# A change to a kernel

A Trainium2 kernel in raw Bass. Each change is traced through the code before it is run; then its result is given, and at the end why.

## The inputs

From the reference program:

~~~python
D_MODEL = 1024
BATCH = 1
SEQ = 256
DEPTH = 2
N_MIXERS = 2
N_SSM_LAYERS = (DEPTH + 1) // 2
N_ATTN_LAYERS = DEPTH // 2
SSM_WIDTH = D_MODEL
SSM_GROUP = 16
SSM_GROUPS = SSM_WIDTH // SSM_GROUP
SSM_STATE = 64
DT_MIN = 1e-3
DT_MAX = 1e-1
HEAD_DIM = 128
N_HEADS = D_MODEL // HEAD_DIM
ATTN_WIDTH = N_HEADS * HEAD_DIM
ROT_DIM = HEAD_DIM // 4
ROPE_THETA = 500000.0
MOBA_BLOCK = 256
MOBA_TOPK = 3
Q_CHUNK = 128
NORM_EPS = 1e-6
MLA_HEADS = 8
MLA_NOPE = 64
MLA_ROPE = 32
MLA_V = 64
MLA_Q_RANK = 256
MLA_KV_RANK = 128
Q_BLOCK = 128
CONV_CH = 512
CONV_WIDTH = 31
RET_HEADS = 4
RET_DK = 128
RET_DV = 256
RET_CHUNK = 128
FFN_HIDDEN = -(-8 * D_MODEL // (3 * 256)) * 256
N_BRANCH = 3
ROPE_BASE = 10000.0
EPS = 1e-6
IN_SPLITS = (MLA_Q_RANK, MLA_KV_RANK, MLA_ROPE, 2 * CONV_CH,
             RET_HEADS * RET_DK, RET_HEADS * RET_DK, RET_HEADS * RET_DV, RET_HEADS * RET_DV,
             N_BRANCH * D_MODEL)
_drawn_inputs = setup_inputs
def setup_inputs(seed=0):
    out = dict(first_inputs(seed))
    for name, value in second_inputs(seed + 1).items():
        if name != "x":
            out[name + "_2"] = value
    return out
def setup_inputs(seed=0):
    import zlib
    import numpy as np
    out = dict(_drawn_inputs(seed))
    spreads = {}
    factors = {'norm_g': 3.538,
     'ssm_a_re': 43.493,
     'ssm_b_glu': 8.0,
     'attn_q_gain': 8.0,
     'attn_k_gain': 8.0,
     'ln_ffn_post_2': 16.783,
     'mla_q_norm_2': 21.819,
     'mla_kv_norm_2': 8.0,
     'conv_ln_g_2': 22.512,
     'conv_ln_b_2': 23.856,
     'ret_gn_g_2': 27.552,
     'ln_mix_post_2': 8.0,
     'ln_ffn_pre_2': 3.658,
     'conv_b_dw_2': 8.0,
     'ret_decay_logits_2': 29.72}
    for name, (base, spread) in spreads.items():
        noise = np.random.default_rng([zlib.crc32(name.encode()), seed]).standard_normal(out[name].shape)
        drawn = base * np.exp(spread * noise) if base else spread * noise
        out[name] = __import__('jax').numpy.asarray(drawn.astype(out[name].dtype))
    for name, factor in factors.items():
        out[name] = (out[name] * factor).astype(out[name].dtype)
    return out
~~~

## The kernel

This version passes the check below. Parts that the changes do not touch are left out, as marked.

~~~python
import math
from contextlib import ExitStack
import numpy as np
import concourse.bass as bass
from concourse import mybir
F32 = mybir.dt.float32
F32R = mybir.dt.float32r
I32 = mybir.dt.int32
ALU = mybir.AluOpType
ACT = mybir.ActivationFunctionType
AX = mybir.AxisListType.X
P = 128
SEQ = 256
TT = SEQ // P
D = 1024
DT = D // P
EPS = 1e-6
GROUPS, GROUP, STATE = 64, 16, 64
SUB = 8
NSUB = SEQ // SUB
Q = GROUPS // 2
PARTS = 4
PQ = Q // PARTS
PCOLS = D // PARTS
JB = P // NSUB
GB = GROUPS // PARTS // JB
# ... lines 27 to 32 left out
CONV, TAPS = 512, 31
PAD = TAPS // 2
RH, RDK, RDV = 4, 128, 256
# ... lines 36 to 38 left out
R = 4
SLOT = 1024
WHOLE = 16
# ... lines 42 to 44 left out
        slots = [(k, min(2, ktiles - k)) for k in range(0, ktiles, 2)]
# ... lines 46 to 65 left out
    slot, off, table, slots = 0, 0, {}, []
    for c, (name, width, parts) in enumerate(chunks):
        table[name] = dict(index=c, width=width, first=slot, n=len(parts))
# ... lines 69 to 78 left out
C_ID, C_MASK = 0, 128
# ... lines 80 to 85 left out
N_CONST = C_INVM + ROPE // 2
# ... lines 87 to 108 left out
PI_IN = 3.1415925
# ... lines 110 to 113 left out
        self.n += 1
        return 1
# ... lines 116 to 122 stand in the diff
    ctx = ExitStack()
    with ctx:
        def sb(name, shape, dt=F32, scope=None):
            return (scope or ctx).enter_context(nc.sbuf_tensor(name, shape, dt))
        def sem(name):
            return ctx.enter_context(nc.semaphore(name))
        raw = sb("weights_raw", [P, R, SLOT])
        with ExitStack() as s0:
            c_alt = sb("c_mats_alt", [P, 4, PQ, SUB * GROUP], F32, s0)
            f0 = sb("hn_F", [P, DT, SEQ], F32, s0)
            bcq = sb("ssm_by_pair", [P, 4, Q, GROUP], F32, s0)
        w_hi = sb("weights_hi", [P, R, SLOT], F32R)
        w_lo = sb("weights_lo", [P, R, SLOT], F32R)
        const = sb("consts", [P, N_CONST])
        ident = const[:, C_ID:C_ID + P]
        xT = sb("x_T", [P, TT, D])
        hT = sb("h_T", [P, TT, D])
        gains = sb("gains", [P, 2, D])
        junk = sb("junk", [P, D])
        stat = sb("stat", [P, 256])
        minus_half = sb("minus_half", [P, 16])
# ... lines 144 to 150 left out
            toep = sb("toeplitz", [P, 2, SUB, PCOLS], F32, s0)
        f_hi = sb("act_F_hi", [P, DT, SEQ], F32R)
        f_lo = sb("act_F_lo", [P, DT, SEQ], F32R)
# ... lines 154 to 156 left out
            ab = sb("ssm_ab", [P, 2, Q], F32, s1)
            pdt = sb("ssm_dt", [P, Q], F32, s1)
            par = sb("ssm_par", [P, 20, Q], F32, s1)
            pw = sb("powers", [P, 2, SUB + 1, Q], F32, s1)
# ... lines 161 to 164 left out
            b_mat = sb("b_mats", [P, 2, PQ, SUB * GROUP], F32, s1)
            c_mat = sb("c_mats", [P, 4, PQ, SUB * GROUP], F32, s1)
# ... lines 167 to 174 left out
            taps_sb = sb("taps", [P, 2 * P], F32, s1)
# ... lines 176 to 241 left out
        mixed_bank = [ctx.enter_context(nc.psum_tensor(f"mixed{i}", [P, 512], F32)) for i in range(2)]
        consts_in, ssm_in = sem("consts_in"), sem("ssm_in")
        x_in4 = [sem(f"x_in{k}") for k in range(DT // 2)]
        dt_in, places_in = sem("dt_in"), sem("places_in")
        col_rows_in, cols_turned, cols_copied = sem("col_rows_in"), sem("cols_turned"), sem("cols_copied")
        d_pattern_made = sem("d_pattern_made")
        pairs_ordered = sem("pairs_ordered")
        minus_powers_made = sem("minus_powers_made")
# ... lines 250 to 255 stand in the diff
        lo_made = sem("weights_lo_made")
        slot_used = sem("slots_used")
# ... lines 258 to 260 left out
        mixed = sem("mixed_ready")
        dt_exp = sem("dt_exp")
        norm_sums = sem("norm_sums")
        norm_roots = sem("norm_roots")
        rows_normed = sem("rows_normed")
        ssm_rates = sem("ssm_rates")
        ssm_mag = sem("ssm_mag")
# ... lines 268 to 270 left out
        sines = sem("sines")
        turn_base = sem("turn_base")
# ... lines 273 to 276 left out
        b_mats_made = sem("b_mats_made")
# ... lines 278 to 293 left out
        gelu_made = sem("gelu_made")
# ... lines 295 to 365 left out
        ssm_mats_in = sem("ssm_mats_in")
# ... lines 367 to 372 left out
        dve_steps = sem("dve_steps")
        pool_steps = sem("pool_steps")
# ... lines 375 to 377 left out
        mix_at, turn_at = {}, {}
        stat_cols = {}
        def stats_of(name, n):
            if name not in stat_cols:
                stat_cols[name] = (sum(k for _, k in stat_cols.values()), n)
            a = stat_cols[name][0]
            return stat[:, a:a + n]
# ... lines 385 to 416 left out
        def gain_row(eng, name):
            n = gain_no[name]
# ... lines 419 to 425 stand in the diff
                while state[0] < min(n, NS):
                    make(state[0])
                    state[0] += 1
# ... lines 429 to 435 stand in the diff
        def _(pe):
            pos = 0
            acc_user = [None, None]
            mix_user = [None, None]
            def whole_slot(s, par, first, last):
                pe.wait_ge(raw_in[pos % R], 16 * (pos // R + 1))
# ... lines 442 to 482 left out
            def run(n):
                nonlocal pos
                for _ in range(n):
                    s = slots[pos]
# ... lines 487 to 493 stand in the diff
                    else:
                        pe.wait_ge(lo_made, pos + 1 - WHOLE)
# ... lines 496 to 510 left out
                    i.then_inc(slot_used, 1)
                    acc_user[par] = s["chunk"]
                    pos += 1
            def mix(name, who, value):
                n = len(mix_at)
                mix_at[name] = (n, pos)
                if mix_user[n % 2]:
# ... lines 518 to 524 stand in the diff
                    nonlocal fed
                    while fed < upto:
                        fed += 1
# ... lines 528 to 535 stand in the diff
                        wait_turned(n - 1)
                    for t in range(TT):
                        who, value = ready(t, k)
                        pe.wait_ge(who, value)
                        for kk in range(min(2, ktiles - k)):
# ... lines 541 to 547 stand in the diff
                wait_turned(len(turn_at))
            def tiles_of(tensor):
                return lambda t, k: tensor[:, t, k * P:(k + 1) * P]
            pe.wait_ge(consts_in, 16)
# ... lines 552 to 566 stand in the diff
                for n in range(2):
                    a = n * P + (SUB - 1) * GROUP
                    i = pe.matmul(b[:, a:a + GROUP], ident, d_pat[:, 2 * qd + n, :], start=False, stop=True, skip_group_check=True)
                i.then_inc(mixed, 1)
                turned_b(qd, 0)
            def turned_b(qd, n):
# ... lines 573 to 576 left out
                i.then_inc(mixed, 1)
            def turned_taps_and_b(qd):
                pe.wait_ge(taps_out, qd + 1)
                b = mix(f"ssm{qd}.taps_T", taps_copied, qd + 1)
                for n in range(2):
                    i = pe.transpose(b[:, n * P:(n + 1) * P], taps_sb[:, n * P:(n + 1) * P], ident)
# ... lines 583 to 594 stand in the diff
                    pe.wait_ge(state_terms_read, qd)
# ... lines 596 to 605 stand in the diff
                i.then_inc(terms_made, 1)
            def own_steps(qd):
                pe.wait_ge(toeplitz_in, 16 * SUB * (qd + 1))
# ... lines 609 to 616 stand in the diff
                                  start=(g < 2), stop=False, skip_group_check=True)
            def states_part(qd):
# ... lines 619 to 626 stand in the diff
                            i = pe.matmul(o, st[rowsel, qd % 2, n // 2, q, :], cm[rowsel, n, q, :], start=False,
# ... lines 628 to 662 stand in the diff
            run(15)
# ... lines 664 to 786 left out
        def _(sp):
            def load_u(qd):
                sp.wait_ge(u_stored[qd // 2], 16 * TT)
                if qd > 1:
                    sp.wait_ge(u_ordered, qd - 1)
                sp.dma_start(u_sub[:, qd % 2, :, :],
                             u_scr[JB * qd:JB * (qd + 1)].rearrange("j (k m) d -> (j k) m d", m=SUB)).then_inc(u_sub_in[qd % 2], 16)
            def toeplitz(qd):
                sp.wait_ge(taps_copied, qd + 1)
                sp.wait_ge(toeplitz_zero, 1)
                if qd > 1:
                    sp.wait_ge(y_ready, 2 * qd - 2)
                taps = taps_T[:, :, :, :].rearrange("p q e c -> p (q e c)")
                for s in range(SUB):
                    sp.dma_start(toep[0:GROUP * (s + 1), qd % 2, s, :], taps[GROUP * (SUB - 1 - s):P, :]).then_inc(toeplitz_in, 16)
            def y_to_rows(qd):
                sp.wait_ge(gelu_made, qd + 1)
                sp.dma_start(y_scr[JB * qd:JB * (qd + 1)].rearrange("j (k l) d -> (j k) l d", l=SUB), y_sub[:, :, :]).then_inc(y_stored, 16)
                sp.wait_ge(y_stored, 16 * (qd + 1))
                cols = slice(qd * PCOLS, (qd + 1) * PCOLS)
# ... lines 807 to 825 stand in the diff
                if s in ssm_steps:
                    ssm_steps[s]()
                if s >= R + WHOLE:
                    sp.wait_ge(lo_made, s - R + 1 - WHOLE)
                elif s >= R:
                    sp.wait_ge(slot_used, s - R + 1)
                src = stream[d["off"]:d["off"] + P * n].rearrange("(p n) -> p n", p=P)
                sp.dma_start(raw[:, s % R, 0:n], src).then_inc(raw_in[s % R], 16)
# ... lines 834 to 838 left out
        def _(act):
            pos = 0
# ... lines 841 to 848 left out
            splits = splitter(make_hi)
# ... lines 850 to 854 left out
            def run(n):
                nonlocal pos
                for name, end in chunks_ending(pos, pos + n):
                    splits(end + R - 1)
                    evac(name)
                pos += n
            def turn_hi(name, dst, ktiles, scale=1.0, k0=0, begin=0, ahead=R - 1):
                for k in range(begin, ktiles, 2):
                    n, p = turn_at[f"{name}.{k // 2}"]
                    splits(p + ahead)
                    act.wait_ge(turned, n + 1)
                    nk = min(2, ktiles - k)
                    act.activation(dst[:, k0 + k:k0 + k + nk, :], turned_bank[n % 2][:, 0:nk * SEQ].rearrange("p (k t) -> p k t", t=SEQ),
                                   ACT.Copy, scale=scale).then_inc(turned_hi, 1)
# ... lines 869 to 880 left out
            def evac(name):
# ... lines 882 to 893 left out
                for t, b in enumerate(banks_of(act, name)):
# ... lines 895 to 938 left out
                    elif kind == "ffn." and t == 0:
                        n = HT // 2 * l + i
                        if n >= 2:
                            act.wait_ge(ffn_hid, n - 1)
# ... lines 943 to 948 stand in the diff
            act.activation(pdt[:, :], pdt[:, :], ACT.Exp).then_inc(dt_exp, 1)
            act.wait_ge(ssm_rates, 1)
            act.activation(par[:, 2, :], par[:, 0, :], ACT.Exp).then_inc(ssm_mag, 1)
            def gained(k):
                n = turn_at[f"hn.{k // 2}"][0]
                act.wait_ge(turned, n + 1)
                for kk in range(2):
# ... lines 956 to 978 stand in the diff
            def pair_c(qd):
                if qd > 0:
                    act.wait_ge(mixed, mix_at[f"ssm{qd - 1}.taps"][0] + 1)
# ... lines 982 to 986 left out
            def mixed_of(name):
                n = mix_at[name][0]
                act.wait_ge(mixed, n + 1)
                return mixed_bank[n % 2]
# ... lines 991 to 996 left out
            def taps(qd):
                b = mixed_of(f"ssm{qd}.taps")
                act.activation(taps_sb[:, :], b[:, 0:2 * P], ACT.Copy).then_inc(taps_out, 1)
                turned_b(qd, 0)
            def turned_taps_and_b(qd):
                b = mixed_of(f"ssm{qd}.taps_T")
                if qd > 0:
                    act.wait_ge(toeplitz_in, 16 * SUB * qd)
                act.activation(taps_T[:, :, :, :].rearrange("p q e c -> p (q e c)"), b[:, 0:2 * P], ACT.Copy).then_inc(taps_copied, 1)
                for n in range(1, 4):
                    turned_b(qd, n)
            def order_u(qd):
                act.wait_ge(u_sub_in[qd % 2], 16 * (qd // 2 + 1))
                if qd > 0:
                    act.wait_ge(mixed, mix_at[f"ssm{qd - 1}.u"][0] + 1)
                act.activation(u_by_group[:, :, :, :], u_sub[:, qd % 2, :, :].rearrange("p m (g c) -> p g m c", c=GROUP), ACT.Copy).then_inc(u_ordered, 1)
            def group_u(qd):
                b = mixed_of(f"ssm{qd}.u")
                if qd > 1:
                    act.wait_ge(y_ready, 2 * qd - 2)
                act.activation(u_group_F[:, qd % 2, :, :], b[:, :].rearrange("p (g k) -> p g k", k=P), ACT.Copy).then_inc(u_groups_copied, 1)
            def gelu_square(qd):
                if qd > 0:
                    act.wait_ge(gelu_made, qd)
                for e in range(2):
                    act.wait_ge(y_ready, 2 * qd + e + 1)
                    x = act.activation(gel[:, e, :], turned_bank[e][:, 0:2 * P], ACT.Square, scale=math.sqrt(0.044715))
                x.then_inc(y_squared, 1)
# ... lines 1025 to 1046 stand in the diff
            pair_c(3)
            group_u(2)
# ... lines 1049 to 1066 stand in the diff
            act.wait_ge(angles, 2)
            n = RDK + ROPE
            flat = scan_w[:, :, :, :].rearrange("p a q k -> p (a q k)")
            act.activation(flat[:, 2 * n:4 * n], flat[:, 2 * n:4 * n], ACT.Sin).then_inc(sines, 1)
# ... lines 1071 to 1074 left out
            def heads(tag, n_heads, dk, qk, probs, probs_t, stt, base, masked, spare, per_gap):
# ... lines 1076 to 1080 left out
                for i in range(n_heads + 1):
# ... lines 1082 to 1089 left out
                    if i < n_heads:
                        b = take(f"{tag}.s{i}")
                        act.wait_ge(max_found, base + i + 1)
                        for t in range(TT):
                            src, col, scale = ((a_s[:, i % 2, t, :], t, 1.0) if masked else
# ... lines 1095 to 1167 left out
        def _(dve):
# ... lines 1169 to 1185 left out
            def run(n):
                nonlocal pos
                for name, end in chunks_ending(pos, pos + n):
                    splits(end + R - 1)
                    evac(name)
                pos += n
            def turn_lo(name, hi, lo, ktiles, scale=1.0, k0=0, begin=0, ahead=R - 1):
                for k in range(begin, ktiles, 2):
                    n, p = turn_at[f"{name}.{k // 2}"]
                    splits(p + ahead)
                    dve.wait_ge(turned_hi, n + 1)
                    nk = min(2, ktiles - k)
                    dve.scalar_tensor_tensor(out=lo[:, k0 + k:k0 + k + nk, :].rearrange("p k t -> p (k t)"),
                                             in0=turned_bank[n % 2][:, 0:nk * SEQ], scalar=scale,
                                             in1=hi[:, k0 + k:k0 + k + nk, :].rearrange("p k t -> p (k t)").bitcast(F32),
                                             op0=ALU.mult, op1=ALU.subtract).then_inc(turned_lo, 1)
            def stt(o, a, s, b, op0=ALU.mult, op1=ALU.mult):
                return dve.scalar_tensor_tensor(out=o, in0=a, scalar=s, in1=b, op0=op0, op1=op1)
            def tt(o, a, b, op):
                return dve.tensor_tensor(o, a, b, op)
            def ts(o, a, s1_, s2_, op0, op1=None):
                return dve.tensor_scalar(o, a, s1_, s2_, op0, op1) if op1 else dve.tensor_scalar(o, a, s1_, s2_, op0)
            def cmul(o_r, o_i, a_r, a_i, b_r, b_i, w):
                tt(w[0], a_r, b_r, ALU.mult).then_inc(dve_steps, count())
                tt(w[1], a_i, b_i, ALU.mult).then_inc(dve_steps, count())
                tt(w[2], a_r, b_i, ALU.mult).then_inc(dve_steps, count())
                tt(w[3], a_i, b_r, ALU.mult).then_inc(dve_steps, count())
                dve.wait_ge(dve_steps, count.n)
                tt(o_r, w[0], w[1], ALU.subtract).then_inc(dve_steps, count())
                tt(o_i, w[2], w[3], ALU.add).then_inc(dve_steps, count())
                dve.wait_ge(dve_steps, count.n)
# ... lines 1217 to 1355 left out
            dve.wait_ge(sines, 1)
            dve.wait_ge(ssm_mag, 1)
            dve.wait_ge(dve_steps, count.n)
            c_, sn_, mag = par[:, 3, :], par[:, 4, :], par[:, 2, :]
# ... lines 1360 to 1371 stand in the diff
                by = [pw[:, c, k:k + 1, :].broadcast_to([P, n, Q]) for c in range(2)]
                cmul(pw[:, 0, k + 1:k + 1 + n, :], pw[:, 1, k + 1:k + 1 + n, :], *by,
# ... lines 1374 to 1378 left out
            for o, a, b, op in ((f_r, lr, li, ALU.add), (f_i, li, lr, ALU.subtract)):
# ... lines 1380 to 1382 left out
                tt(t1, t1, t2, op).then_inc(dve_steps, count())
                dve.wait_ge(dve_steps, count.n)
# ... lines 1385 to 1392 stand in the diff
                dve.tensor_copy(pwb[:, :, m, :], pf[:, :, SUB - 1 - m, :]).then_inc(dve_steps, count())
            dve.wait_ge(dve_steps, count.n)
            def c_mats(qd):
# ... lines 1396 to 1398 left out
                dve.wait_ge(pairs_ordered, 2)
# ... lines 1400 to 1408 left out
                tt(o[3], mi, cr, ALU.mult).then_inc(c_mats_made, 1)
# ... lines 1410 to 1415 stand in the diff
                pr, pi = (pwb[:, c, :, q0:q0 + PQ].rearrange("p m q -> p q m").unsqueeze(3).broadcast_to([P, PQ, SUB, GROUP]) for c in range(2))
                br, bi = (bcq[:, c, q0:q0 + PQ, :].unsqueeze(2).broadcast_to([P, PQ, SUB, GROUP]) for c in range(2))
# ... lines 1418 to 1431 left out
            def last_turns():
# ... lines 1433 to 1435 left out
                b_r, b_i = (ev[:, c, :].unsqueeze(2).broadcast_to([P, Q, n]) for c in range(2))
                w0, w1 = (junk[:, k * Q * n:(k + 1) * Q * n].rearrange("p (q k) -> p q k", k=n) for k in range(2))
                for o, x, y, op in ((0, b_r, b_i, ALU.subtract), (1, b_i, b_r, ALU.add)):
# ... lines 1439 to 1445 stand in the diff
                    i = tt(turn[:, o, :, n:2 * n], w0, w1, op)
# ... lines 1447 to 1489 left out
            def gelu_product(qd):
# ... lines 1491 to 1493 left out
                for g in range(GB):
                    half = slice((g // 2) * P, (g // 2 + 1) * P)
                    x = stt(y_sub[:, :, g * GROUP:(g + 1) * GROUP], gel[:, g % 2, half].rearrange("p (l c) -> p l c", c=GROUP), 1.0,
                            turned_bank[g % 2][:, half].rearrange("p (l c) -> p l c", c=GROUP), ALU.add)
                    if g < GB - 1:
# ... lines 1499 to 1533 stand in the diff
            for t in range(TT):
                stt(yT[:, t, :], zT[:, t, :], a[:, 2 + t:3 + t], yT[:, t, :]).then_inc(dve_steps, count())
# ... lines 1536 to 1542 left out
            def qk_norm_rope(i):
                a = stats_of(f"qk{i}", 16)
                dst = (qT, kT)[i // 2]
                part = slice((i % 2) * 512, (i % 2 + 1) * 512)
                for t in range(TT):
                    dve.wait_ge(squares_made, 2 * i + t + 1)
# ... lines 1549 to 1555 stand in the diff
                for t in range(TT):
                    for h in range(4):
# ... lines 1558 to 1564 stand in the diff
                    dve.wait_ge(attn_qk_roped, 2 * i)
# ... lines 1566 to 1577 left out
            def heads(tag, n_heads, dv, stt_, base, masked, scale_out, spare, per_gap, extra):
# ... lines 1579 to 1583 left out
                for i in range(n_heads + 1):
                    gap()
                    if i < n_heads:
# ... lines 1587 to 1589 left out
                        if masked:
                            src = a_s[:, i % 2, :, :]
# ... lines 1592 to 1820 left out
        def _(pool):
            count = Count()
            def tt(o, a, b, op):
                return pool.tensor_tensor(o, a, b, op)
            def load_gain(n):
                if n >= 4:
                    pool.wait_ge(GAINS[n - 2][1], GAINS[n - 2][2])
                pool.dma_start(gains[:, n % 2, :], rows[n, :].partition_broadcast(P)).then_inc(gain_in[n % 2], 16)
            def roots(o, sums, size, done):
                width = o.shape[1]
                pool.tensor_scalar(o, sums, 1.0 / size, EPS, ALU.mult, ALU.add).then_inc(pool_steps, count())
                pool.wait_ge(pool_steps, count.n)
                tt(o, o, minus_half[:, 0:width], ALU.pow).then_inc(done, 1)
            def roots_of_norm(no):
                a = stats_of(NORMS[no], 4)
# ... lines 1836 to 1857 stand in the diff
            while 2 * n < NSUB:
# ... lines 1859 to 1871 stand in the diff
                    tt(w0[:, :, 0:1].rearrange("p q k -> p (q k)"), v[:, 0, :], v[:, 1, :], ALU.mult).then_inc(pool_steps, count())
                    pool.wait_ge(pool_steps, count.n)
                    tt(v[:, 0, :], v[:, 2, :], v[:, 3, :], ALU.subtract).then_inc(pool_steps, count())
                    pool.tensor_scalar(v[:, 1, :], w0[:, :, 0:1].rearrange("p q k -> p (q k)"), 2.0, None, ALU.mult).then_inc(pool_steps, count())
                    pool.wait_ge(pool_steps, count.n)
                n *= 2
            pool.memset(ev[:, 3, 0:1], 0.0).then_inc(turns_half, 1)
# ... lines 1879 to 1943 left out
    table, slots, total = weight_plan()
# ... lines 1945 to 1970 left out
    parts, block, last = [], None, None
# ... lines 1972 to 1975 left out
        rows = block[s["k"] * P:(s["k"] + s["nk"]) * P]
# ... lines 1977 to 1981 left out
        rows = [a["norm_g"][0], a["ssm_d"][0], a["ssm_b_glu"][0], a["norm_g"][1]]
# ... lines 1983 to 2015 left out
~~~

## The check

Each version is built for the chip and then run in the instruction-level simulator with its race detector on. The run must end, and the outputs must be finite and agree with the reference within bounds. A version can fail by a data race, a semaphore race, a deadlock, NaN or inf, wrong values, a read of memory that it has not written, or a refusal by the build. The simulator fills memory that was never written with NaN and refuses most reads of bytes that still belong to an earlier tile.

## Change 1, to the kernel above

~~~diff
--- before.py
+++ after.py
@@ -116,7 +116,11 @@
 def build(nc, stream, consts, x_in, ssm_ab, ssm_ldt, ssm_bc, rows, qk_gain, positions, decay, conv_p, lat_gain, out):
     table, slots, _ = weight_plan()
     NS = len(slots)
-    for c in table.values():
+    a, b = table["glu.0"]["first"], table["glu.1"]["first"]
+    slots[a:a + DT] = [slots[n] for n in (a, a + 1, b, b + 1, a + 2, b + 2, a + 3, b + 3)]
+    for name, c in table.items():
+        at = [n for n, x in enumerate(slots) if x["chunk"] == name]
+        c["start"], c["end"] = at[0], at[-1] + 1
         c["par"] = 0 if WHOLE // 2 <= c["first"] < WHOLE else c["index"] % 2
     u_scr = nc.dram_tensor("u_scratch", [PARTS * JB, SEQ, GB * GROUP], F32, kind="Internal").ap()
     y_scr = nc.dram_tensor("y_scratch", [PARTS * JB, SEQ, GB * GROUP], F32, kind="Internal").ap()
@@ -250,6 +254,7 @@
         turns_half = sem("turns_half")
         terms_made = sem("terms_made")
         y_squared = sem("y_squared")
+        y_hi_made, y_lo_made = sem("y_hi_made"), sem("y_lo_made")
         y_landed = [sem(f"y_landed{k}") for k in range(PARTS)]
         raw_in = [sem(f"weights_in{i}") for i in range(R)]
         hi_made = sem("weights_hi_made")
@@ -419,7 +424,7 @@
             eng.wait_ge(gain_in[n % 2], 16 * (n // 2))
             return gains[:, n % 2, :]
         def chunks_ending(a, b):
-            return [(n, c["first"] + c["n"]) for n, c in table.items() if a < c["first"] + c["n"] <= b]
+            return [(n, c["end"]) for n, c in table.items() if a < c["end"] <= b]
         def splitter(make):
             state = [0]
             def upto(n):
@@ -429,7 +434,7 @@
             return upto
         def banks_of(eng, name):
             c = table[name]
-            eng.wait_ge(slot_used, c["first"] + c["n"])
+            eng.wait_ge(slot_used, c["end"])
             return [acc[c["par"]][t][:, 0:c["width"]] for t in range(TT)]
         block = ctx.enter_context(nc.Block())
         @block.tensor
@@ -487,7 +492,7 @@
                     c = table[s["chunk"]]
                     par, w = c["par"], s["width"]
                     hi, lo, k0 = f_tiles(s["chunk"])
-                    first, last = pos == c["first"], pos == c["first"] + c["n"] - 1
+                    first, last = pos == c["start"], pos == c["end"] - 1
                     wide = ".ffn." in s["chunk"]
                     if pos < WHOLE:
                         i = whole_slot(s, par, first, last)
@@ -518,7 +523,7 @@
                     pe.wait_ge(mix_user[n % 2][0], mix_user[n % 2][1])
                 mix_user[n % 2] = (who, value)
                 return mixed_bank[n % 2]
-            def turn(name, ktiles, src, ready, feeds=False, late=None):
+            def turn(name, ktiles, src, ready, feeds=False, behind=1):
                 start = len(turn_at)
                 fed = start
                 def feed(upto):
@@ -528,8 +533,6 @@
                         wait_turned(fed)
                         run(1)
                 for k in range(0, ktiles, 2):
-                    if k == late:
-                        feed(len(turn_at))
                     n = len(turn_at)
                     turn_at[f"{name}.{k // 2}"] = (n, pos)
                     if n >= 2:
@@ -541,7 +544,7 @@
                             i = pe.transpose(turned_bank[n % 2][:, kk * SEQ + t * P:kk * SEQ + (t + 1) * P], src(t, k + kk), ident)
                     i.then_inc(turned, 1)
                     if feeds:
-                        feed(n - 1)
+                        feed(n - behind)
                 if feeds:
                     feed(len(turn_at))
             def split_made():
@@ -552,15 +555,14 @@
             pe.wait_ge(col_rows_in, 32)
             pe.transpose(mixed_bank[0][:, 0:2 * DT], col_rows[:, :], const[0:2 * DT, C_ID:C_ID + 2 * DT]).then_inc(cols_turned, 1)
             mix_user[0] = (cols_copied, 1)
-            turn("hn", DT, tiles_of(xT), lambda t, k: (x_in4[k // 2], 16), True)
-            run(4)
+            turn("hn", DT, tiles_of(xT), lambda t, k: (x_in4[k // 2], 16), True, 0)
             def taps(qd):
                 pe.wait_ge(b_mats_made, qd + 1)
                 pe.wait_ge(c_paired, 2 * (qd + 1))
                 b = mix(f"ssm{qd}.taps", taps_out, qd + 1)
-                for q in range(PQ):
-                    o = b[32 * (q % 4):32 * (q % 4) + 32, (q // 4) * P:(q // 4 + 1) * P]
-                    for c in range(2):
+                for c in range(2):
+                    for q in range(PQ):
+                        o = b[32 * (q % 4):32 * (q % 4) + 32, (q // 4) * P:(q // 4 + 1) * P]
                         pe.matmul(o, c_pair[:, c, q, :, :].rearrange("p e c -> p (e c)"), b_mat[:, c, q, :],
                                   start=(c == 0 and q < 4), stop=False, skip_group_check=True)
                 pe.wait_ge(d_pattern_made, 1)
@@ -583,12 +585,13 @@
                 i.then_inc(mixed, 1)
                 for n in range(1, 4):
                     turned_b(qd, n)
-            def state_terms(qd):
+            def turned_u(qd):
                 pe.wait_ge(u_ordered, qd + 1)
                 b = mix(f"ssm{qd}.u", u_groups_copied, qd + 1)
                 for g in range(GB):
                     i = pe.transpose(b[:, g * P:(g + 1) * P], u_by_group[:, g, :, :].rearrange("p m c -> p (m c)"), ident)
                 i.then_inc(mixed, 1)
+            def state_terms(qd):
                 pe.wait_ge(b_T_copied, 4 * (qd + 1))
                 pe.wait_ge(u_groups_copied, qd + 1)
                 if qd > 0:
@@ -596,10 +599,10 @@
                 else:
                     pe.wait_ge(u_copied, 2 * TT)
                 b = acc[1][1]
-                for j in range(JB):
-                    for g in range(GB):
-                        q, e = 2 * j + g // 2, g % 2
-                        for c in range(2):
+                for c in range(2):
+                    for j in range(JB):
+                        for g in range(GB):
+                            q, e = 2 * j + g // 2, g % 2
                             i = pe.matmul(b[64 * e:64 * e + 64, (c * PQ + q) * NSUB:(c * PQ + q + 1) * NSUB],
                                           b_mat_T[:, c, q, 64 * e:64 * e + 64], u_group_F[:, qd % 2, g, j * NSUB:(j + 1) * NSUB],
                                           start=True, stop=True, skip_group_check=True)
@@ -609,8 +612,8 @@
                 pe.wait_ge(u_groups_copied, qd + 1)
                 if qd > 0:
                     pe.wait_ge(gelu_made, qd)
-                for j in range(JB):
-                    for g in range(GB):
+                for g in range(GB):
+                    for j in range(JB):
                         col = (GB * j + g) * GROUP
                         o = turned_bank[g % 2][32 * j:32 * j + 32, (g // 2) * P:(g // 2 + 1) * P]
                         pe.matmul(o, u_group_F[:, qd % 2, g, j * NSUB:(j + 1) * NSUB], toep[:, qd % 2, :, col:col + GROUP],
@@ -619,8 +622,8 @@
                 pe.wait_ge(states_made, qd + 1)
                 pe.wait_ge(c_mats_made, qd + 1)
                 cm = (c_alt, c_mat)[qd % 2]
-                for q in range(PQ):
-                    for n in range(4):
+                for n in range(4):
+                    for q in (0, 2, 4, 6, 1, 3, 5, 7):
                         for e in range(2):
                             o = turned_bank[e][32 * (q // 2):32 * (q // 2) + 32, (q % 2) * P:(q % 2 + 1) * P]
                             rowsel = slice(64 * e, 64 * e + 64)
@@ -628,35 +631,65 @@
                                           stop=(n == 3), skip_group_check=True)
                             if q == PQ - 1 and n == 3:
                                 i.then_inc(y_ready, 1)
+            def turned_y(part):
+                for t in range(TT):
+                    pe.wait_ge(y_landed[part], 16 * TT)
+                b = mix(f"y{part}", y_lo_made, part + 1)
+                for t in range(TT):
+                    for kk in range(2):
+                        i = pe.transpose(b[:, kk * SEQ + t * P:kk * SEQ + (t + 1) * P],
+                                         yT[:, t, (2 * part + kk) * P:(2 * part + kk + 1) * P], ident)
+                i.then_inc(mixed, 1)
+            def glu_slot(part):
+                pe.wait_ge(y_lo_made, part + 1)
+                run(1)
+            run(2)
             taps(0)
             run(1)
             turned_taps_and_b(0)
+            run(1)
+            turned_u(0)
+            run(1)
             state_terms(0)
             run(1)
+            own_steps(0)
+            run(1)
+            states_part(0)
             taps(1)
+            turned_taps_and_b(1)
+            turned_u(1)
             run(1)
-            turned_taps_and_b(1)
-            own_steps(0)
-            states_part(0)
             state_terms(1)
-            run(3)
             taps(2)
+            turned_taps_and_b(2)
+            turned_u(2)
             run(1)
-            turned_taps_and_b(2)
             state_terms(2)
             own_steps(1)
             states_part(1)
             run(1)
             taps(3)
             turned_taps_and_b(3)
+            turned_u(3)
+            run(1)
             state_terms(3)
             own_steps(2)
             states_part(2)
             own_steps(3)
+            turned_y(0)
+            turned_y(1)
+            run(1)
             states_part(3)
-            pe.wait_ge(gelu_made, PARTS)
-            turn("y", DT, tiles_of(yT), lambda t, k: (y_landed[k // 2], 16 * TT), True, DT - 2)
-            run(4)
+            glu_slot(0)
+            glu_slot(1)
+            turned_y(2)
+            glu_slot(0)
+            glu_slot(1)
+            glu_slot(2)
+            glu_slot(2)
+            turned_y(3)
+            glu_slot(3)
+            glu_slot(3)
             turn("yg", DT, tiles_of(yT), lambda t, k: (glu_rows, 2 * (k // 4) + t + 1), True)
             run(4)
             turn("h1", DT, tiles_of(hT), lambda t, k: (rows_normed, t + 1), True)
@@ -807,19 +840,17 @@
                 for t in range(TT):
                     sp.dma_start(yT[:, t, cols].rearrange("p (j d) -> p j d", j=JB),
                                  y_scr[JB * qd:JB * (qd + 1), t * P:(t + 1) * P, :].rearrange("j p d -> p j d")).then_inc(y_landed[qd], 16)
-            ssm_steps = {8: lambda: (load_u(0), load_u(1)), 12: lambda: load_u(2), 13: lambda: toeplitz(0), 15: lambda: toeplitz(1),
-                         16: lambda: load_u(3), 18: lambda: y_to_rows(0), 19: lambda: toeplitz(2),
-                         20: lambda: (y_to_rows(1), toeplitz(3), y_to_rows(2), y_to_rows(3))}
-            sp.dma_start(ab[:, :, :], ssm_ab).then_inc(ssm_in, 16)
-            sp.dma_start(const[:, C_ID:C_ID + P], consts[:, C_ID:C_ID + P]).then_inc(consts_in, 16)
-            for n in range(2):
-                sp.dma_start(col_rows[n * DT:(n + 1) * DT, :], rows[n, :].rearrange("(k p) -> k p", p=P)).then_inc(col_rows_in, 16)
+            ssm_steps = {9: lambda: (load_u(0), load_u(1)), 11: lambda: toeplitz(0), 13: lambda: (load_u(2), load_u(3)),
+                         15: lambda: toeplitz(1), 16: lambda: (y_to_rows(0), toeplitz(2)),
+                         19: lambda: (toeplitz(3), y_to_rows(1), y_to_rows(2)), 21: lambda: y_to_rows(3)}
             for s, d in enumerate(slots):
                 n = d["nk"] * d["width"]
                 if s < DT // 2:
                     cols = slice(s * 2 * P, (s + 1) * 2 * P)
                     sp.dma_start(xT[:, :, cols], x_in[:, :, cols]).then_inc(x_in4[s], 16)
-                if s == DT // 2:
+                if s == 0:
+                    sp.dma_start(const[:, C_ID:C_ID + P], consts[:, C_ID:C_ID + P]).then_inc(consts_in, 16)
+                if s == 2:
                     sp.dma_start(bc[:, :, :, :], ssm_bc).then_inc(ssm_mats_in, 16)
                 if s == DT // 2 + 2:
                     sp.dma_start(const[:, C_MASK:C_INVR], consts[:, C_MASK:C_INVR]).then_inc(tables_in, 16)
@@ -943,6 +974,7 @@
                         act.activation(ffn_t[:, i % 2, :], b, ACT.Tanh, scale=0.5).then_inc(ffn_tanh, 1)
             for e in range(2):
                 act.dma_start(pdt[64 * e:64 * e + 64, :], ssm_ldt[e, :].partition_broadcast(STATE)).then_inc(dt_in, 16)
+            act.dma_start(ab[:, :, :], ssm_ab).then_inc(ssm_in, 16)
             act.dma_start(const[:, C_INVR:], consts[:, C_INVR:]).then_inc(rates_in, 16)
             act.dma_start(posi[:, :], positions).then_inc(places_in, 16)
             act.wait_ge(dt_in, 32)
@@ -956,23 +988,26 @@
                     x = act.activation(f0[:, k + kk, :], turned_bank[n % 2][:, kk * SEQ:(kk + 1) * SEQ], ACT.Copy,
                                        scale=cols_F[:, k + kk:k + kk + 1])
                 x.then_inc(turned_hi, 1)
+            def by_pair(c):
+                act.wait_ge(ssm_mats_in, 16)
+                for n in range(2):
+                    x = act.activation(bcq[:, 2 * c + n, :, :], bc[:, 2 * c + n, :, :].rearrange("p c q -> p q c"), ACT.Copy,
+                                       scale=-1.0 if c and n else 1.0)
+                x.then_inc(pairs_ordered, 1)
             act.wait_ge(cols_copied, 1)
             gained(0)
-            gained(2)
             act.wait_ge(angles, 1)
             act.activation(par[:, 3:5, :].rearrange("p a q -> p (a q)"), ang_w[:, 2 * Q:4 * Q], ACT.Sin).then_inc(sines, 1)
+            gained(2)
+            by_pair(0)
             gained(4)
+            by_pair(1)
+            gained(6)
             for k in range(DT // 2):
                 act.wait_ge(x_in4[k], 16)
             a = stats_of("hn", 6)
             for t in range(TT):
                 squares(xT[:, t, :], a[:, t:t + 1], norm_sums, t + 1)
-            gained(6)
-            act.wait_ge(ssm_mats_in, 16)
-            for n in range(4):
-                x = act.activation(bcq[:, n, :, :], bc[:, n, :, :].rearrange("p c q -> p q c"), ACT.Copy, scale=-1.0 if n == 3 else 1.0)
-                if n % 2:
-                    x.then_inc(pairs_ordered, 1)
             act.wait_ge(powers_made, 1)
             act.activation(minus_pi[:, :, :], pw[:, 1, 1:SUB + 1, :], ACT.Copy, scale=-1.0).then_inc(minus_powers_made, 1)
             run(4)
@@ -1025,22 +1060,26 @@
             def gelu_tanh(qd):
                 act.wait_ge(gelu_in, qd + 1)
                 act.activation(gel[:, :, :], gel[:, :, :], ACT.Tanh, scale=math.sqrt(2.0 / math.pi)).then_inc(gelu_tanh_made, 1)
+            def y_hi(part):
+                b = mixed_of(f"y{part}")
+                act.activation(f_hi[:, 2 * part:2 * part + 2, :], b.rearrange("p (k t) -> p k t", t=SEQ), ACT.Copy,
+                               scale=0.5).then_inc(y_hi_made, 1)
             act.wait_ge(c_pairs_zero, 1)
             pair_c(0)
+            taps(0)
             order_u(0)
+            turned_taps_and_b(0)
+            group_u(0)
             run(4)
-            taps(0)
-            turned_taps_and_b(0)
+            order_u(1)
             pair_c(1)
-            group_u(0)
-            order_u(1)
+            gelu_square(0)
             taps(1)
             turned_taps_and_b(1)
             pair_c(2)
-            gelu_square(0)
             group_u(1)
+            gelu_tanh(0)
             order_u(2)
-            gelu_tanh(0)
             evac("ssm_in.2")
             taps(2)
             turned_taps_and_b(2)
@@ -1049,18 +1088,23 @@
             order_u(3)
             gelu_square(1)
             gelu_tanh(1)
-            evac("ssm_in.3")
-            pos = WHOLE
             taps(3)
             turned_taps_and_b(3)
             group_u(3)
             gelu_square(2)
             gelu_tanh(2)
+            y_hi(0)
+            y_hi(1)
+            pos = WHOLE
             act.wait_ge(y_ready, 2 * (PARTS - 1))
-            splits(WHOLE + R - 1)
+            splits(WHOLE + 2)
+            evac("ssm_in.3")
             gelu_square(3)
             gelu_tanh(3)
-            turn_hi("y", f_hi, DT, 0.5)
+            splits(WHOLE + R - 1)
+            y_hi(2)
+            splits(WHOLE + R + 2)
+            y_hi(3)
             run(8)
             turn_hi("yg", f_hi, DT, 0.125)
             run(4)
@@ -1360,12 +1404,6 @@
             tt(pw[:, 0, 1, :], mag, c_, ALU.mult).then_inc(dve_steps, count())
             tt(pw[:, 1, 1, :], mag, sn_, ALU.mult).then_inc(dve_steps, count())
             w4 = [par[:, k, :] for k in (16, 17, 18, 19)]
-            for k in range(3):
-                src = (c_, sn_) if k == 0 else (par[:, 14, :], par[:, 15, :])
-                cmul(par[:, 14, :], par[:, 15, :], *src, *src, w4)
-                tt(par[:, 13, :], *((mag, mag) if k == 0 else (par[:, 13, :], par[:, 13, :])), ALU.mult).then_inc(dve_steps, count())
-                dve.wait_ge(dve_steps, count.n)
-            dve.tensor_copy(par[:, 12, :], par[:, 13, :]).then_inc(turn_base, 1)
             wide = gelu_w[:, :, :].rearrange("p t n -> p (t n)").rearrange("p (a t q) -> p a t q", a=4, q=Q)
             cmul(pw[:, 0, 2, :], pw[:, 1, 2, :], pw[:, 0, 1, :], pw[:, 1, 1, :], pw[:, 0, 1, :], pw[:, 1, 1, :], w4)
             for k, n in ((2, 2), (4, 4)):
@@ -1385,8 +1423,7 @@
                 tt(o, t1, rden, ALU.mult).then_inc(dve_steps, count())
                 dve.wait_ge(dve_steps, count.n)
             by = [f.unsqueeze(1).broadcast_to([P, SUB, Q]) for f in (f_r, f_i)]
-            w4 = [junk[:, n * SUB * Q:(n + 1) * SUB * Q].rearrange("p (m q) -> p m q", q=Q) for n in range(4)]
-            dve.wait_ge(norm_sums, TT)
+            w4 = [c_mat[:, 2, 2 * n:2 * n + 2, :].rearrange("p a b -> p (a b)").rearrange("p (m q) -> p m q", q=Q) for n in range(4)]
             pf = fpw[:, :, :, :]
             cmul(pf[:, 0], pf[:, 1], pw[:, 0, 0:SUB, :], pw[:, 1, 0:SUB, :], *by, w4)
             for m in range(SUB):
@@ -1410,6 +1447,8 @@
             def b_mats(qd):
                 if qd > 0:
                     dve.wait_ge(mixed, mix_at[f"ssm{qd - 1}.bt3"][0] + 1)
+                else:
+                    dve.wait_ge(norm_sums, TT)
                 q0 = PQ * qd
                 dve.wait_ge(pairs_ordered, 1)
                 tmp = junk[:, :].rearrange("p (q m c) -> p q m c", m=SUB, c=GROUP)
@@ -1439,7 +1478,7 @@
                     if o:
                         dve.wait_ge(dve_steps, count.n)
                     else:
-                        dve.wait_ge(b_mats_made, 2)
+                        dve.wait_ge(b_mats_made, 1)
                     tt(w0, a_r, x, ALU.mult).then_inc(dve_steps, count())
                     tt(w1, a_i, y, ALU.mult).then_inc(dve_steps, count())
                     dve.wait_ge(dve_steps, count.n)
@@ -1499,35 +1538,45 @@
                         x.then_inc(dve_steps, count())
                     else:
                         x.then_inc(gelu_made, 1)
+            def y_lo(part):
+                b = mixed_bank[mix_at[f"y{part}"][0] % 2]
+                dve.wait_ge(y_hi_made, part + 1)
+                two = slice(2 * part, 2 * part + 2)
+                stt(f_lo[:, two, :].rearrange("p k t -> p (k t)"), b[:, :], 0.5,
+                    f_hi[:, two, :].rearrange("p k t -> p (k t)").bitcast(F32), ALU.mult, ALU.subtract).then_inc(y_lo_made, 1)
             b_mats(0)
             c_mats(0)
-            b_mats(1)
+            c_mats(1)
             last_turns()
             scan_states(0)
-            c_mats(1)
+            b_mats(1)
+            c_mats(2)
             gelu_sum(0)
+            b_mats(2)
             evac("ssm_in.2")
-            b_mats(2)
             gelu_product(0)
             scan_states(1)
-            c_mats(2)
+            b_mats(3)
             gelu_sum(1)
-            b_mats(3)
+            c_mats(3)
             gelu_product(1)
             scan_states(2)
-            c_mats(3)
             gelu_sum(2)
-            evac("ssm_in.3")
             gelu_product(2)
             scan_states(3)
+            evac("ssm_in.3")
             pos = WHOLE
+            y_lo(0)
             dve.wait_ge(slot_used, WHOLE)
             dve.wait_ge(c_paired, 2 * PARTS)
-            splits(WHOLE + 2)
+            splits(WHOLE + 1)
             gelu_sum(3)
+            y_lo(1)
             gelu_product(3)
-            splits(WHOLE + R - 1)
-            turn_lo("y", f_hi, f_lo, DT, 0.5)
+            splits(WHOLE + 3)
+            y_lo(2)
+            splits(WHOLE + R + 1)
+            y_lo(3)
             for k in range(PARTS):
                 dve.wait_ge(y_landed[k], 16 * TT)
             a = stats_of("hn", 6)
@@ -1549,7 +1598,7 @@
                     dve.tensor_reduce(a[:, 4 * t:4 * t + 4], sq[:, t, :].rearrange("p (h d) -> p h d", d=HD), AX, ALU.add).then_inc(squares_summed, 1)
                 c = table[f"attn_in.{i}"]
                 if i < 3:
-                    splits(c["first"] + c["n"] + R)
+                    splits(c["end"] + R)
                 dve.wait_ge(qk_roots, i + 1)
                 dve.wait_ge(qk_gain_in, 32)
                 v = [dst[:, t, part].rearrange("p (h d) -> p h d", d=HD) for t in range(TT)]
@@ -1558,7 +1607,7 @@
                         n = 8 + 4 * t + h
                         stt(v[t][:, h, :], v[t][:, h, :], a[:, n:n + 1], qkg[:, i // 2, :]).then_inc(dve_steps, count())
                 if i < 3:
-                    splits(c["first"] + c["n"] + R + 1)
+                    splits(c["end"] + R + 1)
                 dve.wait_ge(dve_steps, count.n)
                 half = ROT // 2
                 if i > 0:
@@ -1836,22 +1885,27 @@
                 for t in range(TT):
                     pool.wait_ge(norm_sums, 2 * no + t + 1)
                     roots(a[:, 2 + t:3 + t], a[:, t:t + 1], D, norm_roots)
+            for n in range(2):
+                pool.dma_start(col_rows[n * DT:(n + 1) * DT, :], rows[n, :].rearrange("(k p) -> k p", p=P)).then_inc(col_rows_in, 16)
             pool.memset(toep[:, :, :, :], 0.0).then_inc(toeplitz_zero, 1)
             pool.wait_ge(minus_half_set, 1)
-            a = stats_of("hn", 6)
-            for t in range(TT):
-                pool.wait_ge(norm_sums, t + 1)
-                pool.tensor_scalar(a[:, 2 + t:3 + t], a[:, t:t + 1], 1.0 / D, EPS, ALU.mult, ALU.add).then_inc(pool_steps, count())
-                pool.wait_ge(pool_steps, count.n)
-                tt(a[:, 2 + t:3 + t], a[:, 2 + t:3 + t], minus_half[:, 0:1], ALU.pow).then_inc(pool_steps, count())
-                pool.wait_ge(pool_steps, count.n)
-                pool.tensor_scalar(a[:, 4 + t:5 + t], a[:, 2 + t:3 + t], 0.5, None, ALU.mult).then_inc(norm_roots, 1)
-            u8, v = par[:, 14:16, :], ev
-            pool.wait_ge(turn_base, 1)
+            v = ev
             pool.memset(turn[:, 0, :, 0:1], 1.0).then_inc(pool_steps, count())
             pool.memset(turn[:, 1, :, 0:1], 0.0).then_inc(pool_steps, count())
-            pool.tensor_copy(v[:, 0:2, :], u8).then_inc(pool_steps, count())
-            pool.tensor_copy(rho[:, :, :], par[:, 12, :].unsqueeze(2).broadcast_to([P, Q, NSUB])).then_inc(pool_steps, count())
+            pool.wait_ge(ssm_mag, 1)
+            pool.wait_ge(sines, 1)
+            for k in range(3):
+                c_, sn_ = (v[:, 0, :], v[:, 1, :]) if k else (par[:, 3, :], par[:, 4, :])
+                mag = par[:, 13 if k else 2, :]
+                tt(v[:, 2, :], c_, c_, ALU.mult).then_inc(pool_steps, count())
+                tt(v[:, 3, :], sn_, sn_, ALU.mult).then_inc(pool_steps, count())
+                tt(par[:, 14, :], c_, sn_, ALU.mult).then_inc(pool_steps, count())
+                tt(par[:, 13, :], mag, mag, ALU.mult).then_inc(pool_steps, count())
+                pool.wait_ge(pool_steps, count.n)
+                tt(v[:, 0, :], v[:, 2, :], v[:, 3, :], ALU.subtract).then_inc(pool_steps, count())
+                pool.tensor_scalar(v[:, 1, :], par[:, 14, :], 2.0, None, ALU.mult).then_inc(pool_steps, count())
+                pool.wait_ge(pool_steps, count.n)
+            pool.tensor_copy(rho[:, :, :], par[:, 13, :].unsqueeze(2).broadcast_to([P, Q, NSUB])).then_inc(pool_steps, count())
             pool.wait_ge(pool_steps, count.n)
             pool.memset(rho[:, :, 0:1], 0.0).then_inc(pool_steps, count())
             n = 1
@@ -1859,13 +1913,22 @@
                 a_r, a_i = (turn[:, c, :, 0:n] for c in range(2))
                 b_r, b_i = (v[:, c, :].unsqueeze(2).broadcast_to([P, Q, n]) for c in range(2))
                 w0, w1 = (x[:, 0:Q * n].rearrange("p (q k) -> p q k", k=n) for x in (
-                    c_mat[:, 0, :, :].rearrange("p q n -> p (q n)"), c_mat[:, 1, :, :].rearrange("p q n -> p (q n)")))
+gel[:, 0, :], gel[:, 1, :]))
                 for o, x, y, op in ((0, b_r, b_i, ALU.subtract), (1, b_i, b_r, ALU.add)):
                     tt(w0, a_r, x, ALU.mult).then_inc(pool_steps, count())
                     tt(w1, a_i, y, ALU.mult).then_inc(pool_steps, count())
                     pool.wait_ge(pool_steps, count.n)
                     tt(turn[:, o, :, n:2 * n], w0, w1, op).then_inc(pool_steps, count())
                     pool.wait_ge(pool_steps, count.n)
+                if n == 2:
+                    a = stats_of("hn", 6)
+                    for t in range(TT):
+                        pool.wait_ge(norm_sums, t + 1)
+                        pool.tensor_scalar(a[:, 2 + t:3 + t], a[:, t:t + 1], 1.0 / D, EPS, ALU.mult, ALU.add).then_inc(pool_steps, count())
+                        pool.wait_ge(pool_steps, count.n)
+                        tt(a[:, 2 + t:3 + t], a[:, 2 + t:3 + t], minus_half[:, 0:1], ALU.pow).then_inc(pool_steps, count())
+                        pool.wait_ge(pool_steps, count.n)
+                        pool.tensor_scalar(a[:, 4 + t:5 + t], a[:, 2 + t:3 + t], 0.5, None, ALU.mult).then_inc(norm_roots, 1)
                 if 2 * n < NSUB:
                     tt(v[:, 2, :], v[:, 0, :], v[:, 0, :], ALU.mult).then_inc(pool_steps, count())
                     tt(v[:, 3, :], v[:, 1, :], v[:, 1, :], ALU.mult).then_inc(pool_steps, count())
~~~

### Trace

1. The hunks in order.
 - Plan: the glu slots are permuted, and `start`/`end` replace `first+n` in `chunks_ending`, `banks_of` and the first/last flags.
 - New semaphores `y_hi_made`, `y_lo_made`.
 - `turn`: `late` is replaced by `behind`.
 - PE: `hn` feeds with behind 0; `taps`, `state_terms`, `own_steps` and `states_part` get new loop orders; `turned_u` is split off; `turned_y` uses the mixed banks; `glu_slot` and a new schedule are added; the `gelu_made` wait before the y turn is removed.
 - SP: `ssm_steps` is re-timed and loads are moved.
 - ACT: `ab` load, `by_pair`, `y_hi`, new order and split targets.
 - DVE: the power loop and `turn_base` are removed, scratch goes to `c_mat`, there is `y_lo`, a new order and new split targets.
 - Pool: loads `col_rows`, makes the eighth powers in `ev` and `par`, scratch goes to `gel`, and `norm_roots` sits inside the loop.

2. Slot plan. WHOLE = 16 and glu.0, glu.1 hold four slots each, so a = 16, b = 20. After the permutation, positions 16..23 hold glu.0 k0, glu.0 k1, glu.1 k0, glu.1 k1, glu.0 k2, glu.1 k2, glu.0 k3, glu.1 k3. glu.0 has start 16 and end 23; glu.1 has start 18 and end 24. Each entry carries its own `off`, so SP still reads the right bytes. The `glu_slot` parts 0,1,0,1,2,2,3,3 match this order.

3. Do the reordered accumulations lose partial sums? In `taps`, c=0, q=0..3 starts each of the four quadrants, q=4..7 overwrites where the bits are clear, and c=1 adds. In `own_steps`, g=0 and g=1 start each quadrant of their banks and g=2,3 write the other columns without start. By the Trainium skill's PSUM page, a start clears only bits, over bank and quadrant, so both orders keep their sums. In `state_terms` every product is single. In `states_part`, q=7, n=3 is still last for each bank e, so `y_ready` is sound.

4. Pool powers. k=0 reads `par` 3, 4 and 2 after `sines` and `ssm_mag`. v2 and v3 are squares, `par` 14 the product, `par` 13 the squared magnitude; a wait precedes v0 and v1, and another precedes the next trip. Three trips give the eighth power, as before. The `gel` scratch needs Q*n columns, 32*8 = 256 at the last trip, n=8, equal to the 2*P columns that `gelu_square` writes per e. The next user of `gel` runs after `y_ready`, hence after the scan that needs the turns. The missing `turn_base` increment leaves with its only printed wait.

5. DVE scratch `c_mat[:, 2, 2n:2n+2, :]` is 2*128 = 256 = SUB*Q elements, and n=3 ends at index 8 = PQ. `cmul` waits for its steps before `c_mats(1)` reuses the tensor. The removed `norm_sums` wait returns in `b_mats(0)`, before `junk` is touched. This closes.

6. Could `y_hi(0)` overwrite the `toep` bytes that share its space? It waits on `mixed` for y0, and PE issues y0 after `own_steps(3)`. Matmuls complete in program order according to the TensorE page of the Trainium skill, so the Toeplitz reads are over. The y mixes are n = 28..31. y2 waits `y_lo_made` 1 and y3 waits 2, so no bank is overwritten before its readers finish. `y_lo` follows `y_hi_made`, so ACT and DVE do not read the bank together.

7. Is the removed `gelu_made` wait needed for the turned banks? `yg` needs `glu_rows`, which needs all glu slots, hence `y_landed[3]`, which SP issues only after `gelu_made` 4. Closed by that chain.

8. Early schedule. `hn` feeds four slots and `run(2)` gives pos 6. Later pos is 10 before `own_steps(0)` and 11 after the run that follows; `turned_u(1)` then run gives 12, then 13, 14, 15, and the run after `turned_y(1)` gives 16. SP step 9 needs `slot_used` 5 from s=8, and step 11 needs 7. Step 13 needs 9, and `u_ordered` 2 comes from ACT after evacuating ssm_in.1, which pos 8 permits. No cycle appears here.

9. Late schedule, PE side. From pos 16 every slot executes `pe.wait_ge(lo_made, pos + 1 - WHOLE)`. The order is 16, 17, `turned_y(2)`, 18, 19, 20, 21, `turned_y(3)`, 22, 23. Needed `lo_made` values are 1, 2, then 3, 4, 5, 6, and only then the y3 transpose.

10. Late schedule, DVE side. The splitter does `while state[0] < min(n, NS): make(state[0])`, so `splits(n)` covers indices below n. The body of the DVE `make` is left out. SP's wait `lo_made >= s - R + 1 - WHOLE`, which is 1 at s=20, places the first increment at slot 16.
 - `splits(WHOLE + 1)` = 17 makes slot 16, `lo_made` 1.
 - After `gelu_product(3)`, `splits(WHOLE + 3)` = 19 makes 17 and 18, `lo_made` 3.
 - After `y_lo(2)`, `splits(WHOLE + R + 1)` = 21 makes 19 and 20, `lo_made` 5.
 - Then `y_lo(3)` waits `y_hi_made` 4.

11. Does anything raise `lo_made` to 6 before `y_lo(3)` passes? PE uses slots 16 to 20 with values 1 to 5. At pos 21, the second `glu_slot(2)`, it waits for 6. ACT has run `splits(WHOLE + R + 2)` = 22, so the high part of slot 21 exists, and ACT then waits in `y_hi(3)` for `mixed` n=31. That increment stands in `turned_y(3)`, after slot 21 on PE. DVE waits for ACT, ACT for PE, PE for DVE. The next DVE split comes after `y_lo(3)`.

12. Is the index reading consistent with the old code? There the y turns 4, 5, 6 were recorded at pos 16, and `splits(19)` covered slots 16..18. PE ran slot 16 after turn 6 and, by `late`, slots 17 and 18 before turn 7, needing `lo_made` 3, exactly what index 18 supplies. Turn 7 was recorded at pos 19. The reading holds, and the new target is one slot short.

13. Weighing. Accumulation orders, scratch moves and the `toep` overlap close by the lines above. The remaining fault is a cycle over the low part of slot 21, independent of timing: PE at `lo_made >= 6`, DVE at `y_hi_made >= 4`, ACT at `mixed >= 32`. The forecast is that the run stops in a deadlock before any output is written.

Verdict before the run: it deadlocks (chance of passing: 10 in 100).

### Result

The version failed with a data race.

~~~text
RaceCondition: Single-core race (core 0)
READ(powers) without proper synchronization with prior op WRITE(powers) which is DVE instruction #28, but this READ is only synchronized with DVE instructions through #27.
Prior Instruction I-10960 : DVE TensorTensor wait:S[dve_steps]>=21 out=[dt.float32@powers_set+32:[[576, 128], [1, 32]]] in=[dt.float32@ssm_par_set+64:[[640, 128], [1, 32]], dt.float32@ssm_par_set+96:[[640, 128], [1, 32]]] op=AluOpType.mult  update:S[dve_steps]++1
Current Instruction I-10962 : DVE TensorTensor out=[dt.float32@ssm_par_set+512:[[640, 128], [1, 32]]] in=[dt.float32@powers_set+32:[[576, 128], [1, 32]], dt.float32@powers_set+32:[[576, 128], [1, 32]]] op=AluOpType.mult  update:S[dve_steps]++1
~~~

## Trying a fix

The message names DVE write #28, `tt(pw[:, 0, 1, :], mag, c_, ALU.mult)`, into `powers`. The first product of the following `cmul`, which squares `pw[:, 0, 1, :]`, reads it while synchronized only through #27. `cmul` waits after its four products and at its end, never before them. The deleted loop over `k` held waits between the write and this read; removing it exposed the read. The imaginary power has the same hole, since the second product squares `pw[:, 1, 1, :]`. One `dve_steps` wait after both writes must supply the order for both. Steps 10 and 11 of the trace also find a later cycle: slot 21 needs `lo_made` 6, but `splits(WHOLE + R + 1)` stops at 5 before `y_lo(3)`. That target must be one higher.

~~~diff
--- before.py
+++ after.py
@@ -1404,4 +1404,5 @@
             tt(pw[:, 0, 1, :], mag, c_, ALU.mult).then_inc(dve_steps, count())
             tt(pw[:, 1, 1, :], mag, sn_, ALU.mult).then_inc(dve_steps, count())
+            dve.wait_ge(dve_steps, count.n)
             w4 = [par[:, k, :] for k in (16, 17, 18, 19)]
             wide = gelu_w[:, :, :].rearrange("p t n -> p (t n)").rearrange("p (a t q) -> p a t q", a=4, q=Q)
@@ -1576,5 +1577,5 @@
             splits(WHOLE + 3)
             y_lo(2)
-            splits(WHOLE + R + 1)
+            splits(WHOLE + R + 2)
             y_lo(3)
             for k in range(PARTS):
~~~

The wait counts both power writes before the first square reads them. The target 22 makes slot 21 before `y_lo(3)`; ACT makes its high part before `y_hi(3)`, and slot 17, whose buffer it takes, is used before `turned_y(2)`, so no new cycle arises. The risk is a hidden fault: Pool now writes `par` 13 and 14 beside DVE, and left-out lines may use those rows. On balance a pass is somewhat likelier than not. Chance of passing: 62 in 100.

The patched version passed the check.

The run confirms that the two lines together pass; the patched version was not run on a chip. The wait cures the race on both power-1 writes. No run tested the raised split target alone: its `lo_made` counts rest on a DVE `make` whose body is left out, so the deadlock remains a likely second fault, not an observed one.

## Why change 1 failed

Before the change, three `cmul` calls with their `dve.wait_ge(dve_steps, count.n)` lines lay between the power-1 writes and the squares. `count.n` already included both writes, so those waits covered them.

The rule is in the Trainium skill's page on VectorE perf modes: the DRAIN emitted after every DVE op does not make a same-engine read-after-write safe. That page also measured that one intervening DVE op removes the stale read. By program order one op lies between each write and its first read here, so harm on a chip is unclear (not run).

The trace in hindsight. Steps 4 and 5 stopped short. What step 5 says of the scratch and the `norm_sums` wait holds, and so does what step 4 says of the `turn_base` increment, but neither asks what order the waits of the deleted DVE loop, which step 1 lists, gave to its neighbours. The printed `cmul`, read against the two `pw` writes, would have shown the gap.

Steps 9 to 12 named a deadlock, and the recount holds: `splits(WHOLE + R + 1)` falls one slot short of slot 21. The failing run stopped earlier, at the race, so the deadlock was not observed. The patched version has `splits(WHOLE + R + 2)`, which covers slot 21, so it does not have that cycle. Step 13 was wrong to call that cycle the only remaining fault and to forecast that the run would stop there.

To carry over. When a block is deleted or moved off an engine, list the semaphore waits inside it, including those in helpers such as `cmul`, and check that each earlier access that they ordered is still ordered before the later accesses that conflict with it, also where both are on the same engine.
